# A change to a kernel

A Trainium2 kernel in Tile for eight cores. Each change is traced through the code before it is run; then its result is given, and at the end why.

## The inputs

From the reference program:

~~~python
D_MODEL = 1024
BATCH = 1
SEQ = 256
DEPTH = 2
MIX_WIDTH = D_MODEL // 2
N_BRANCH = 3
A_WIDTH = MIX_WIDTH
A_BLOCKS = 8
A_BLOCK = A_WIDTH // A_BLOCKS
A_CONV = 4
A_C = 8.0
B_HEADS = 4
B_DK = MIX_WIDTH // B_HEADS
B_DV = MIX_WIDTH // B_HEADS
B_WIDTH = B_HEADS * B_DV
B_CONV = 4
B_CHUNK = 64
C_HEADS = 4
C_DV = MIX_WIDTH // C_HEADS
C_DK = C_DV // 2
C_WIDTH = C_HEADS * C_DV
C_RANK = 16
C_TAU = 16.0
C_CHUNK = 64
FFN_HIDDEN = -(-(8 * D_MODEL) // (3 * 256)) * 256
IN_SPLITS = (
    A_WIDTH, A_WIDTH,
    3 * B_HEADS * B_DK, B_WIDTH, B_HEADS, B_HEADS,
    C_HEADS * C_DK, C_HEADS * C_DK, C_WIDTH, C_RANK, C_WIDTH,
    N_BRANCH * D_MODEL,
)
IN_WIDTH = sum(IN_SPLITS)
kernel_name = "hybrid_rglru_gdn_gla_deepnorm"
~~~

The reference program's inputs, by name, type and shape, before any split over the cores:

~~~text
x: bfloat16 [1, 256, 1024]
w_in: bfloat16 [2, 1024, 7704]
a_conv_w: bfloat16 [2, 4, 512]
a_conv_b: bfloat16 [2, 512]
a_w_r: bfloat16 [2, 8, 64, 64]
a_b_r: bfloat16 [2, 512]
a_w_i: bfloat16 [2, 8, 64, 64]
a_b_i: bfloat16 [2, 512]
a_lambda: bfloat16 [2, 512]
b_conv_w: bfloat16 [2, 4, 1536]
b_a_log: bfloat16 [2, 4]
b_dt_bias: bfloat16 [2, 4]
b_norm_w: bfloat16 [2, 128]
c_w_g2: bfloat16 [2, 16, 256]
c_b_g2: bfloat16 [2, 256]
c_norm_w: bfloat16 [2, 128]
gate_b: bfloat16 [2, 3072]
w_branch: bfloat16 [2, 3, 512, 1024]
w_out: bfloat16 [2, 1024, 1024]
ln1_g: bfloat16 [2, 1024]
ln1_b: bfloat16 [2, 1024]
ffn_w1: bfloat16 [2, 1024, 2816]
ffn_w3: bfloat16 [2, 1024, 2816]
ffn_w2: bfloat16 [2, 2816, 1024]
ln2_g: bfloat16 [2, 1024]
ln2_b: bfloat16 [2, 1024]
~~~

## The kernel

This version passes the check below. Parts that the changes do not touch are left out, as marked.

~~~python
import math
from concourse import mybir
import concourse.bass as bass
AF = mybir.ActivationFunctionType
ALU = mybir.AluOpType
BF = mybir.dt.bfloat16
F32 = mybir.dt.float32
I32 = mybir.dt.int32
U8 = mybir.dt.uint8
GROUPS = [list(range(8))]
L = 2
ALPHA = (2.0 * L) ** 0.25
C8 = ("core_a", "core_b", "hbm")
C4 = ("core_b", "hbm")
NEG = -1.0e30
LNEXP = "natural_log_exp_and_others"
SILU = "silu_and_others"
def input_shard_spec():
    return {
        "w_branch": (None, None, None, C8),
        "w_out": (None, None, C8),
        "ffn_w1": (None, None, C8),
        "ffn_w3": (None, None, C8),
        "ffn_w2": (None, None, C8),
        "a_conv_w": (None, None, C4),
        "a_conv_b": (None, C4),
        "a_b_r": (None, C4),
        "a_b_i": (None, C4),
        "a_lambda": (None, C4),
        "a_w_r": (None, C4, None, None),
        "a_w_i": (None, C4, None, None),
        "b_a_log": (None, C4),
        "b_dt_bias": (None, C4),
        "c_w_g2": (None, None, C4),
        "c_b_g2": (None, C4),
    }
def kernel(tc, ins, outs):
    nc = tc.nc
    out = outs[0]
    pid = nc.partition_id()
    spid = pid
    h4 = spid % 4
    s2 = spid // 4
    import contextlib
    st = contextlib.ExitStack()
    with st:
# ... lines 47 to 52 left out
        def T(shape, dt=F32, name="t"):
            cnt[0] += 1
            if in_layer[0] == "arm":
                sz = (4 if dt in (F32, I32) else 2)
                for d in shape[1:]:
                    sz *= d
                sz = -(-sz // 256) * 256 if sz > 64 else 64
                name = "arm%d" % sz
                k = occ.get(name, 0)
                occ[name] = k + 1
                if sz == 1024:
                    k %= 30
                return pool.tile(shape, dt, name="%s_%d" % (name, cnt[0]), tag="%s@%d" % (name, k))
            if in_layer[0]:
                k = occ.get(name, 0)
                occ[name] = k + 1
                if name in ("u1", "u3", "fth", "tg_"):
                    k %= 2
                return pool.tile(shape, dt, name="%s_%d" % (name, cnt[0]), tag="%s@%d" % (name, k))
            if name in ("xt", "xT", "y", "gth"):
                k = {"xt": 0, "xT": 0}.get(name, occ.setdefault(name, 0))
                occ[name] = occ.get(name, 0) + 1
                if name == "y":
                    k %= 2
                if name == "gth":
                    k = 0
                return pool.tile(shape, dt, name="%s_%d" % (name, cnt[0]), tag="%s@%d" % ({"xt": "mT"}.get(name, name), k))
            return pool.tile(shape, dt, name="%s_%d" % (name, cnt[0]))
        def PS(dt=F32, hold=False):
            cnt[0] += 1
            if hold:
                return psp.tile([128, 512], F32, name="ph_%d" % cnt[0], tag="psh")
            pk[0] += 1
            return psp.tile([128, 512 if dt == F32 else 1024], dt, name="ps_%d" % cnt[0], tag="ps%d" % (pk[0] % 5))
        def PG(i):
            cnt[0] += 1
            return psp.tile([128, 512], F32, name="pg_%d" % cnt[0], tag="pg%d" % i)
        V, A, G, PE, SP = nc.vector, nc.scalar, nc.gpsimd, nc.tensor, nc.sync
        mm = PE.matmul
        xt = T([128, 2, 1024], BF, "xt")
        A.dma_start(out=xt[:], in_=ins["x"][0].rearrange("(b p) f -> p b f", p=128))
        w_in = ins["w_in"]
        wm = []
        wg = []
        wbr, wout, w1, w3, w2 = [], [], [], [], []
        def col(l, off, n):
            return w_in[l][:, bass.ds(off, n)].rearrange("(k p) c -> p k c", p=128)
        for l in range(L):
            m = T([128, 8, 656], BF, "wm")
            wm.append(m)
            g_ = T([128, 8, 384], BF, "wg")
            wg.append(g_)
            wbr.append(T([128, 12, 128], BF, "wbr"))
            wout.append(T([128, 8, 128], BF, "wout"))
            w1.append(T([128, 8, 352], BF, "w1"))
            w3.append(T([128, 8, 352], BF, "w3"))
            w2.append(T([128, 8, 3, 128], BF, "w2"))
        def load_win(l):
            m = wm[l]
            SP.dma_start(out=m[:, :, 128:256], in_=col(l, 1536 + h4 * 128 - s2 * 1536, 128))
            SP.dma_start(out=m[:, :, 640:656], in_=col(l, 3072 + s2 * 1032, 16))
            SP.dma_start(out=m[:, :, 0:128], in_=col(l, 1024 + h4 * 128 + s2 * 2568, 128))
            SP.dma_start(out=m[:, :, 256:384], in_=col(l, 2048 + h4 * 128 + s2 * 2072, 128))
            SP.dma_start(out=m[:, :, 384:512], in_=col(l, 2560 + h4 * 128 - s2 * 2048, 128))
            SP.dma_start(out=m[:, :, 512:576], in_=col(l, 3080 + h4 * 64, 64))
            SP.dma_start(out=m[:, :, 576:640], in_=col(l, 3336 + h4 * 64, 64))
        def load_gates(l):
            for i in range(3):
                SP.dma_start(out=wg[l][:, :, i * 128:(i + 1) * 128], in_=col(l, 4632 + i * 1024 + spid * 128, 128))
        def load_rest(l):
            SP.dma_start(out=wbr[l][:], in_=ins["w_branch"][l].rearrange("g (t p) d -> p (g t) d", p=128))
            SP.dma_start(out=wout[l][:], in_=ins["w_out"][l].rearrange("(t p) d -> p t d", p=128))
            SP.dma_start(out=w1[l][:], in_=ins["ffn_w1"][l].rearrange("(t p) d -> p t d", p=128))
            SP.dma_start(out=w3[l][:], in_=ins["ffn_w3"][l].rearrange("(t p) d -> p t d", p=128))
            v = ins["ffn_w2"][l].rearrange("(r q) d -> q r d", q=352)
            SP.dma_start(out=w2[l][:, :, 0, :], in_=v[0:128])
            SP.dma_start(out=w2[l][:, :, 1, :], in_=v[128:256])
            SP.dma_start(out=w2[l][0:96, :, 2, :], in_=v[256:352])
        rows = T([128, 128], BF, "rows")
        G.memset(rows[:], 0.0)
        prow = {}
        nrow = [0]
        def addrows(name, n, src):
            r = nrow[0]
            prow[name] = r
            A.dma_start(out=rows[r:r + n, 0:src.shape[-1]], in_=src)
            nrow[0] += n
        load_win(0)
        for l in range(L):
            addrows(("bconv", l), 12, ins["b_conv_w"][l].rearrange("t (j c) -> t j c", j=3)[:, :, bass.ds(h4 * 128, 128)])
        addrows("aconv", 8, ins["a_conv_w"].rearrange("l t c -> (l t) c"))
        for n in ("a_conv_b", "a_b_r", "a_b_i", "a_lambda", "b_norm_w", "c_norm_w", "c_b_g2"):
            addrows(n, 2, ins[n][:, :])
        addrows("gate_b", 6, ins["gate_b"].rearrange("l (i d) -> (l i) d", i=3)[:, bass.ds(spid * 128, 128)])
        for n in ("ln1_g", "ln1_b", "ln2_g", "ln2_b"):
            addrows((n, "own"), 2, ins[n][:, bass.ds(spid * 128, 128)])
        rows2 = T([64, 128], BF, "rows2")
        prow2 = {}
        for i, (n, l) in enumerate((("ln1_g", 0), ("ln1_b", 0), ("ln2_g", 0), ("ln2_b", 0), ("ln1_g", 1), ("ln1_b", 1), ("ln2_g", 1), ("ln2_b", 1))):
            prow2[(n, l)] = i * 8
            A.dma_start(out=rows2[i * 8:(i + 1) * 8, :], in_=ins[n][l].rearrange("(k c) -> k c", k=8))
        xo = T([128, 2, 128], BF, "xo")
        A.dma_start(out=xo[:], in_=ins["x"][0].rearrange("(b p) f -> p b f", p=128)[:, :, bass.ds(spid * 128, 128)])
        alog = T([128, 2], BF, "alog")
        A.dma_start(out=alog[:], in_=ins["b_a_log"].rearrange("l o -> o l").broadcast_to([128, 2]))
        dtb = T([128, 2], BF, "dtb")
        A.dma_start(out=dtb[:], in_=ins["b_dt_bias"].rearrange("l o -> o l").broadcast_to([128, 2]))
        wr = T([128, L, 128], BF, "wr")
        wi = T([128, L, 128], BF, "wi")
        G.memset(wr[:], 0.0)
        G.memset(wi[:], 0.0)
        for j in range(2):
            A.dma_start(out=wr[j * 64:(j + 1) * 64, :, j * 64:(j + 1) * 64], in_=ins["a_w_r"][:, j].rearrange("l i j -> i l j"))
            A.dma_start(out=wi[j * 64:(j + 1) * 64, :, j * 64:(j + 1) * 64], in_=ins["a_w_i"][:, j].rearrange("l i j -> i l j"))
        wg2 = T([16, L, 64], BF, "wg2")
        A.dma_start(out=wg2[:], in_=ins["c_w_g2"].rearrange("l r k -> r l k"))
        load_gates(0)
        load_rest(0)
        load_win(1)
        gbrow = T([2, 1024], BF, "gbrow")
        A.dma_start(out=gbrow[0:1, :], in_=ins["ln2_g"][1:2, :])
        A.dma_start(out=gbrow[1:2, :], in_=ins["ln2_b"][1:2, :])
        identf = T([128, 128], F32, "identf")
        G.memset(identf[:], 0.0)
        G.affine_select(out=identf[:], in_=identf[:], pattern=[[-1, 128]], compare_op=ALU.not_equal, fill=1.0, base=0, channel_multiplier=1)
        identb = T([128, 128], BF, "identb")
        V.tensor_copy(out=identb[:], in_=identf[:])
        onesf = T([128, 256], F32, "onesf")
        V.memset(onesf[:], 1.0)
        onesb = T([128, 128], BF, "onesb")
        V.memset(onesb[:], 1.0)
        zb = T([128, 128], BF, "zb")
        G.memset(zb[:], 0.0)
        m_ji = T([128, 128], BF, "m_ji")
        G.affine_select(out=m_ji[:], in_=zb[:], pattern=[[1, 128]], compare_op=ALU.is_gt, fill=NEG, base=0, channel_multiplier=-1)
        m_at = T([128, 128], BF, "m_at")
        G.affine_select(out=m_at[:], in_=zb[:], pattern=[[1, 128]], compare_op=ALU.is_ge, fill=NEG, base=0, channel_multiplier=-1)
        m_jj = T([128, 3, 128], BF, "m_jj")
        m_aa = T([128, 3, 128], BF, "m_aa")
        for b in range(2):
            V.tensor_copy(out=m_jj[:, b, :], in_=m_ji[:])
            V.tensor_copy(out=m_aa[:, b, :], in_=m_at[:])
# ... lines 195 to 197 left out
        G.affine_select(out=triu[:], in_=onesf[:, 0:128], pattern=[[1, 128]], compare_op=ALU.is_ge, fill=0.0, base=0, channel_multiplier=-1)
        mk8 = T([128, 128], U8, "mk8")
        V.tensor_copy(out=mk8[:], in_=triu[:])
        bd = T([128, 128], F32, "bd")
        G.affine_select(out=bd[:].rearrange("p (b c) -> p b c", b=8), in_=onesf[:, 0:128].rearrange("p (b c) -> p b c", b=8), pattern=[[-16, 8], [0, 16]], compare_op=ALU.is_ge, fill=0.0, base=0, channel_multiplier=1)
        G.affine_select(out=bd[:].rearrange("p (b c) -> p b c", b=8), in_=bd[:].rearrange("p (b c) -> p b c", b=8), pattern=[[16, 8], [0, 16]], compare_op=ALU.is_ge, fill=0.0, base=15, channel_multiplier=-1)
        bdn = T([128, 128], F32, "bdn")
        V.tensor_scalar(out=bdn[:], in0=bd[:], scalar1=-1.0, scalar2=1.0, op0=ALU.mult, op1=ALU.add)
        bd2 = T([128, 2, 128], BF, "bd2")
        bdn2 = T([128, 2, 128], BF, "bdn2")
        id2 = T([128, 2, 128], BF, "id2")
        for b in range(2):
            V.tensor_copy(out=bd2[:, b, :], in_=bd[:])
            V.tensor_copy(out=bdn2[:, b, :], in_=bdn[:])
            V.tensor_copy(out=id2[:, b, :], in_=identb[:])
        eps6 = T([128, 1], F32, "eps6")
        V.memset(eps6[:], 1e-6)
        pt = PS(BF)
        PE.transpose(pt[:, 0:128], rows[:], identb[:])
        prm = T([128, 128], F32, "prm")
        V.tensor_copy(out=prm[:], in_=pt[:, 0:128])
        pt2 = PS(BF)
        PE.transpose(pt2[:, 0:64], rows2[:], identb[0:64, 0:64])
        lngb = T([128, 8, 8], BF, "lngb")
        V.tensor_copy(out=lngb[:], in_=pt2[:, 0:64].rearrange("p (w k) -> p k w", w=8))
        def P(name, off=0, n=128):
            return prm[0:n, prow[name] + off:prow[name] + off + 1]
        alogf = T([128, 2], F32, "alogf")
        A.activation(alogf[:], alog[:], AF.Exp)
        dtbf = T([128, 2], F32, "dtbf")
        V.tensor_copy(out=dtbf[:], in_=dtb[:])
        half = T([128, 128], F32, "half")
        V.tensor_scalar(out=half[:], in0=prm[:], scalar1=0.5, scalar2=None, op0=ALU.mult)
        def PH(name, off=0, n=128):
            return half[0:n, prow[name] + off:prow[name] + off + 1]
        xT = [T([128, 8, 256], BF, "xT"), None]
        for k in range(8):
            p = PS(BF)
            for b in range(2):
                PE.transpose(p[:, b * 128:(b + 1) * 128], xt[:, b, k * 128:(k + 1) * 128], identb[:])
            (V.tensor_copy if k % 2 else A.copy)(xT[0][:, k, :], p[:, 0:256])
        p = PS(BF)
        for b in range(2):
            PE.transpose(p[:, b * 128:(b + 1) * 128], xo[:, b, :], identb[:])
        xal = T([128, 256], F32, "xal")
        V.tensor_scalar(out=xal[:], in0=p[:, 0:256], scalar1=ALPHA, scalar2=None, op0=ALU.mult)
        act = {"bb": None, "since": [], "pre": None}
        def nosync(a, b):
            tc.add_manual_dep(a, b.name, mybir.DependencyInfo(mybir.DependencyClass.NoSync, mybir.DependencyReason.DATA), reason="table order")
        def _act_bb():
            bb = nc.cur_bb
            if act["bb"] is not bb:
                act.update(bb=bb, since=[], pre=None)
        def ACTV(*a, **k):
            _act_bb()
            ins = A.activation(*a, **k)
            if act["pre"] is not None:
                nosync(ins.ins, act["pre"])
            act["since"].append(ins.ins)
            return ins
        def table(name, after=()):
            _act_bb()
            p = A.preload_act_table_set(name)
            for q in act["since"]:
                nosync(p.ins, q)
            if act["pre"] is not None:
                nosync(p.ins, act["pre"])
            for q in after:
                nosync(p.ins, q.ins)
            act.update(since=[], pre=p.ins)
        table(LNEXP)
        sp4 = T([128, 2, L], F32, "sp4")
        nl = T([128, L], F32, "nl")
        V.tensor_scalar(out=nl[:], in0=prm[:, prow["a_lambda"]:prow["a_lambda"] + L], scalar1=-1.0, scalar2=None, op0=ALU.mult)
        ybuf = T([128, 256], BF, "ybuf")
        yac = T([128, 2, 256], BF, "yac")
# ... lines 274 to 276 left out
        def allgathers(*prs):
            with tc.collective(replica_groups=GROUPS, shared_outs=[d for d, _, _ in prs], sems=len(prs)) as cc:
                for sem, (d, s_, pat) in zip(cc.sems, prs):
                    cc.remote_dma_broadcast_einops(d, s_, remote_sem=sem, repeat=pat)
                for sem, (d, s_, pat) in zip(cc.sems, prs):
                    cc.wait_inc(sem, 16, acquire=[d])
        def allgather(dst, src, pat="R p f -> S p R f"):
            allgathers((dst, src, pat))
        def softplus_tiny(y, n, w):
            na = T([128, w], F32, "sp")
            V.scalar_tensor_tensor(out=na[0:n], in0=y, scalar=-1.0, in1=y, op0=ALU.mult, op1=ALU.min)
            e = T([128, w], F32, "sp")
            ACTV(e[0:n], na[0:n], AF.Exp)
            l1 = T([128, w], F32, "sp")
            ACTV(l1[0:n], e[0:n], AF.Ln, bias=1.0)
            r = T([128, w], F32, "sp")
            V.scalar_tensor_tensor(out=r[0:n], in0=y, scalar=0.0, in1=l1[0:n], op0=ALU.max, op1=ALU.add)
            return r
        sp = softplus_tiny(nl[:], 128, L)
        V.tensor_scalar(out=sp4[:, 0, :], in0=sp[:], scalar1=4.0, scalar2=None, op0=ALU.mult)
        V.tensor_scalar(out=sp4[:, 1, :], in0=sp[:], scalar1=-4.0, scalar2=None, op0=ALU.mult)
        table(SILU)
        dgb, dga = [], []
        dgb = [T([128, 3, 4, 128], BF, "dgb")] * L
        dga = [T([128, 4, 128], BF, "dga")] * L
        def make_dg(l):
            for j in (1, 0, 2):
                for t in range(4):
                    V.tensor_scalar(out=dgb[l][:, j, t, :], in0=identb[:], scalar1=P(("bconv", l), t * 3 + j), scalar2=None, op0=ALU.mult)
                if j == 1:
                    for t in range(4):
                        V.tensor_scalar(out=dga[l][:, t, :], in0=identb[:], scalar1=P("aconv", l * 4 + t), scalar2=None, op0=ALU.mult)
        make_dg(0)
        def proj(x, wt, c0, n, fold, ps=None, o=0, main=True, tail=True):
            if ps is None:
                ps = PS()
            if main:
                for k in range(8):
                    mm(ps[0:n, o:o + 256], lhsT=wt[:, k, c0:c0 + n], rhs=x[:, k, :], start=(k == 0), stop=(k == 7 and fold is None))
            if tail and fold is not None:
                crow = fold["crow"][id(wt)]
                mm(ps[0:n, o:o + 256], lhsT=crow[0:2, c0:c0 + n], rhs=fold["ms"][0:2, :], start=False, stop=True)
            return ps
        def evict(o, ps, fold, eng=None):
            if fold is None:
                (eng or V.tensor_copy)(o, ps)
            else:
                n = ps.shape[0]
                V.tensor_tensor(out=o, in0=ps, in1=fold["rs"][0:n, :], op=ALU.mult)
        crows = {}
        for l in range(L):
            for nm, wt, n in (("wm", wm, 656), ("wg", wg, 384), ("w1", w1, 352), ("w3", w3, 352)):
                if l == 0 and nm in ("wm", "wg"):
                    continue
                crows[id(wt[l])] = T([2, n], BF, "crow")
        def make_crow(which, wt, n):
            cr = crows[id(wt)]
            for c in range(0, n, 512):
                e = min(n, c + 512)
                ps = PS()
                for k in range(8):
                    mm(ps[0:2, 0:e - c], lhsT=lngb[:, k, which:which + 2], rhs=wt[:, k, c:e], start=(k == 0), stop=(k == 7))
                A.copy(cr[:, c:e], ps[0:2, 0:e - c])
        def conv_pe(buf, dg):
            ps = PS()
            for t in range(4):
                mm(ps[:, 0:256], lhsT=dg[:, t, :], rhs=buf[:, t:t + 256], start=(t == 0), stop=(t == 3))
            return ps
        def sig_exp(x, s=None):
            s = T([128, 256], F32, "sg") if s is None else s
            ACTV(s[:], x, AF.Exp, scale=-1.0)
            ACTV(s[:], s[:], AF.Ln, bias=1.0)
            ACTV(s[:], s[:], AF.Exp, scale=-1.0)
            return s
        def rmsgate(pso, gz, dst):
            sq = T([128, 256], BF, "rsq")
            ACTV(sq[:], pso, AF.Square)
            pss = PS()
            mm(pss[:, 0:256], lhsT=onesb[:], rhs=sq[:], start=True, stop=True)
            t = T([128, 256], F32, "rt")
            V.tensor_tensor(out=t[:], in0=pso, in1=gz[:], op=ALU.mult)
            lv = T([128, 256], F32, "rl")
            ACTV(lv[:], pss[:, 0:256], AF.Ln, scale=1.0 / 128, bias=eps6[:])
            rs = T([128, 256], F32, "rr")
            ACTV(rs[:], lv[:], AF.Exp, scale=-0.5)
            return V.tensor_tensor(out=dst, in0=t[:], in1=rs[:], op=ALU.mult)
        class Gates:
            def __init__(self, l, x, fold, pgs):
                self.l, self.x, self.fold = l, x, fold
                self.ps = pgs
                self.ops = []
                for i in range(3):
                    ps, o = self.ps[i // 2], (i % 2) * 256
                    for k in range(8):
                        self.ops.append((ps, o, i, k))
                    if fold is not None:
                        self.ops.append((ps, o, i, 8))
            def fill(self, n):
                for ps, o, i, k in self.ops[:n]:
                    if k < 8:
                        mm(ps[:, o:o + 256], lhsT=wg[self.l][:, k, i * 128:(i + 1) * 128], rhs=self.x[:, k, :], start=(k == 0), stop=(k == 7 and self.fold is None))
                    else:
                        mm(ps[:, o:o + 256], lhsT=self.fold["crow"][id(wg[self.l])][0:2, i * 128:(i + 1) * 128], rhs=self.fold["ms"][0:2, :], start=False, stop=True)
                self.ops = self.ops[n:]
            def finish(self, last=None):
                self.fill(99)
                with (tc.issue_after(last.ins) if last is not None else contextlib.nullcontext()):
                    self.evict()
            def evict(self):
                table(SILU)
                for i in (0, 2, 1):
                    src = self.ps[i // 2][:, (i % 2) * 256:(i % 2) * 256 + 256]
                    if self.fold is not None:
                        u = T([128, 256], F32, "ug")
                        evict(u[:], src, self.fold)
                        src = u[:]
                    ACTV(gth[:, i, :], src, AF.Tanh, scale=0.5, bias=PH("gate_b", self.l * 3 + i))
        def branch_b1(l, x, fold, pg1, pp):
            w = wm[l]
            dg = dgb[l]
            r = {}
            def silu_e(ps):
                xc = T([128, 256], F32, "xc")
                V.tensor_scalar(out=xc[:], in0=ps, scalar1=-80.0, scalar2=None, op0=ALU.max)
                return xc, sig_exp(xc[:])
# ... lines 402 to 408 left out
            def clamp(ps, xc=None):
                xc = T([128, 256], F32, "xc") if xc is None else xc
                V.tensor_scalar(out=xc[:], in0=ps, scalar1=-80.0, scalar2=None, op0=ALU.max)
                return xc
# ... lines 413 to 417 left out
            for b in range(2):
                for k in range(8):
                    mm(pcol[:, 4 + b * 2:6 + b * 2], lhsT=x[:, k, b * 128:(b + 1) * 128], rhs=wab[l][:, k, :], start=(k == 0), stop=(k == 7 and fold is None))
                if fold is not None:
                    mm(pcol[:, 4 + b * 2:6 + b * 2], lhsT=fold["ms"][0:2, b * 128:(b + 1) * 128], rhs=cab[:], start=False, stop=True)
            pcq = conv_pe(bufq, dg[:, 0])
            pcv = conv_pe(bufv, dg[:, 2])
            y4 = T([128, 4], F32, "y4")
            for b in range(2):
                sc = fold["cols"][:, b, 2:3] if fold is not None else 1.0
                V.tensor_scalar(out=y4[:, b:b + 1], in0=pcol[:, 4 + b * 2:5 + b * 2], scalar1=sc, scalar2=None, op0=ALU.mult)
                V.tensor_scalar(out=y4[:, 2 + b:3 + b], in0=pcol[:, 5 + b * 2:6 + b * 2], scalar1=sc, scalar2=dtbf[:, l:l + 1], op0=ALU.mult, op1=ALU.add)
# ... lines 430 to 437 left out
            def sumsq(t, i):
                sq = T([128, 256], BF, "sq")
                V.tensor_tensor(out=sq[:], in0=t[:], in1=t[:], op=ALU.mult)
                for b in range(2):
                    mm(pcol[:, i * 2 + b:i * 2 + b + 1], lhsT=sq[:, b * 128:(b + 1) * 128], rhs=onesb[:, 0:1], start=True, stop=True)
# ... lines 443 to 473 left out
            def scores(ps, t):
                mm(ps[:, 0:128], lhsT=k_[:, 0:128], rhs=t[:, 0:128], start=True, stop=True)
                mm(ps[:, 128:256], lhsT=k_[:, 128:256], rhs=t[:, 128:256], start=True, stop=True)
                mm(ps[:, 256:384], lhsT=k_[:, 0:128], rhs=t[:, 128:256], start=True, stop=True)
            def dec_mask(pa, m):
                mm(pa[:, 0:384], lhsT=identb[:], rhs=m[:].rearrange("p a b -> p (a b)"), start=True, stop=False)
            def dec_bc(pa, which, i):
                mm(pa[:, i * 128:(i + 1) * 128], lhsT=ccols[:, which, min(i, 1):min(i, 1) + 1].broadcast_to([128, 128]), rhs=identf[:], start=False, stop=(i == 2))
            def dec_exp(pa, e, i):
                ACTV(e[:, i * 128:(i + 1) * 128], pa[:, i * 128:(i + 1) * 128], AF.Exp, bias=ccols[:, 2, i % 2:i % 2 + 1])
# ... lines 484 to 517 left out
        def side_1(r):
            lnss, ccols, cg, NTb, pkk, e = (r[n] for n in ("lnss", "ccols", "cg", "NTb", "pkk", "e"))
            V.tensor_tensor(out=NTb[:, 2, :], in0=pkk[:, 256:384], in1=e[:, 256:384], op=ALU.mult)
            t = T([128, 2], F32, "c2")
            V.tensor_scalar(out=t[:], in0=lnss[:, 0:2], scalar1=-0.5, scalar2=-0.5 * math.log(128.0), op0=ALU.mult, op1=ALU.add)
            V.tensor_tensor(out=ccols[:, 1, :], in0=cg[:], in1=t[:], op=ALU.add)
            PE.transpose(r["ptn"][:, 256:384], NTb[:, 2, :], identb[:])
        def side_v1(r):
            v = T([128, 256], BF, "s")
            V.tensor_tensor(out=v[:], in0=r["xcv"][:], in1=r["sgv"][:], op=ALU.mult)
            return v
        def side_v2(r, v):
            rh, beta = r["rh"], r["beta"]
            ptv = PS(BF)
            for b in range(2):
                PE.transpose(ptv[:, b * 128:(b + 1) * 128], v[:, b * 128:(b + 1) * 128], identb[:])
            for b in range(2):
                ACTV(rh[:, b, :], ptv[:, b * 128:(b + 1) * 128], AF.Copy, scale=beta[:, b:b + 1])
        def side_z(r):
            V.scalar_tensor_tensor(out=r["gz"][:], in0=r["sgz"][:], scalar=P("b_norm_w", r["l"]), in1=r["zc"][:], op0=ALU.mult, op1=ALU.mult)
        def branch_b2(r, gates):
            Dn, Dt, X1, Ln_, rh, att = r["Dn"], r["Dt"], r["X1"], r["Ln_"], r["rh"], r["att"]
            def as3(p, a=2):
                return p[:, 0:a * 128].rearrange("p (a b) -> p a b", a=a)
            def prod(lhs, rhs, eng, acc=None, name="sqn"):
                ps = PS()
                for b in range(2):
                    mm(ps[:, b * 128:(b + 1) * 128], lhsT=lhs[:, b, :], rhs=rhs[:, b, :], start=True, stop=True)
                o = T([128, 2, 128], BF, name)
                if acc is not None:
                    V.tensor_tensor(out=o[:], in0=as3(ps), in1=acc[:], op=ALU.add)
                else:
                    eng(o[:], as3(ps))
                return o
            def vc(o, i):
                V.tensor_copy(out=o, in_=i)
            def wide(lhs, R):
                ps = PS()
                mm(ps[:, 0:128], lhsT=lhs[:, 0, :], rhs=R[:, 0, :], start=True, stop=True)
                mm(ps[:, 128:384], lhsT=lhs[:, 1, :], rhs=R[:, 1:3, :].rearrange("p a b -> p (a b)"), start=True, stop=True)
                return as3(ps, 3)
# ... lines 559 to 581 left out
            M = prod(TDt, Ln_, vc)
# ... lines 583 to 600 left out
            U = T([128, 3, 128], BF, "W3")
# ... lines 602 to 614 left out
        def branch_ac(l, x, fold, pp):
            w = wm[l]
            dg = dga[l]
            table(SILU)
            buf, ag = cbuf[:, 1], pp
            pc = conv_pe(buf, dg)
            xab = T([128, 256], BF, "xab")
            V.tensor_scalar(out=xab[:], in0=pc[:, 0:256], scalar1=P("a_conv_b", l), scalar2=None, op0=ALU.add)
            xaf = T([128, 256], F32, "xaf")
            ACTV(xaf[:], pc[:, 0:256], AF.Identity, bias=P("a_conv_b", l))
            sqg = T([128, 256], F32, "sqg")
            ACTV(sqg[:], ag[:], AF.Square)
# ... lines 627 to 629 left out
            psri = PS()
            mm(psri[:, 0:256], lhsT=wr[:, l, :], rhs=xab[:], start=True, stop=True)
            mm(psri[:, 256:512], lhsT=wi[:, l, :], rhs=xab[:], start=True, stop=True)
            thr = T([128, 256], F32, "thr")
            ACTV(thr[:], psri[:, 0:256], AF.Tanh, scale=0.5, bias=PH("a_b_r", l))
            thi = T([128, 256], F32, "thi")
            ACTV(thi[:], psri[:, 256:512], AF.Tanh, scale=0.5, bias=PH("a_b_i", l))
            V.tensor_scalar(out=sqg[:], in0=sqg[:], scalar1=0.044715, scalar2=1.0, op0=ALU.mult, op1=ALU.add)
            V.tensor_tensor(out=sqg[:], in0=sqg[:], in1=ag[:], op=ALU.mult)
# ... lines 639 to 643 left out
            pl = PS()
            mm(pl[0:64, 0:256], lhsT=wg2[:, l, :], rhs=gb[:], start=True, stop=True)
            xx = T([64, 256], F32, "xx")
            V.tensor_scalar(out=xx[:], in0=pl[0:64, 0:256], scalar1=P("c_b_g2", l, 64), scalar2=None, op0=ALU.add)
            na = T([64, 256], F32, "na")
            V.scalar_tensor_tensor(out=na[:], in0=xx[:], scalar=-1.0, in1=xx[:], op0=ALU.mult, op1=ALU.min)
            vb = cbuf[:, 0, 3:259]
            r2 = T([128, 256], F32, "r2")
            ACTV(r2[:], cbuf[:, 2, 3:259], AF.Silu)
            table(LNEXP)
            e = T([64, 256], F32, "e")
            ACTV(e[:], na[:], AF.Exp)
# ... lines 656 to 693 left out
            U = T([128, 2, 128], BF, "Uc")
# ... lines 695 to 697 left out
            gz = T([128, 256], F32, "gzc")
            G.tensor_scalar(out=gz[:], in0=r2[:], scalar1=P("c_norm_w", l), scalar2=None, op0=ALU.mult)
            pat = PS()
            mm(pat[:, 0:128], lhsT=kk[:, 0, :], rhs=qq[:, 0, :], start=True, stop=True)
# ... lines 702 to 722 left out
        def stats_send(z, gname, l, xdst):
            zg = T([128, 256], BF, "zg")
            V.tensor_scalar(out=zg[:], in0=z[:], scalar1=prm[:, prow[(gname + "_g", "own")] + l:prow[(gname + "_g", "own")] + l + 1], scalar2=None, op0=ALU.mult)
            zbt = T([128, 256], BF, "zbt")
            A.copy(zbt[:], z[:])
            sq = T([128, 256], BF, "zsq")
            ACTV(sq[:], z[:], AF.Square)
            pst = PS()
            for b in range(2):
                mm(pst[:, b:b + 1], lhsT=zbt[:, b * 128:(b + 1) * 128], rhs=onesb[:, 0:1], start=True, stop=True)
            for b in range(2):
                mm(pst[:, 2 + b:3 + b], lhsT=sq[:, b * 128:(b + 1) * 128], rhs=onesb[:, 0:1], start=True, stop=True)
            sts = T([128, 4], F32, "sts")
            V.tensor_copy(out=sts[:], in_=pst[:, 0:4])
            sta = T([128, 8, 4], F32, "sta")
            allgathers((xdst[:], zg[:], "R p f -> S p R f"), (sta[:], sts[:], "R p f -> S p R f"))
            return sta
# ... lines 740 to 756 left out
        def ms_rows(colsb):
            pm = PS()
            for b in range(2):
                mm(pm[0:2, b * 128:(b + 1) * 128], lhsT=colsb[:, b, 0:2], rhs=identb[:], start=True, stop=True)
            ms = T([2, 256], BF, "ms")
            A.copy(ms[:], pm[0:2, 0:256])
            return ms
        def fold_state(sta):
            cols, colsb = stats_cols(sta)
            ms = ms_rows(colsb)
            pr = PS()
            for b in range(2):
                mm(pr[:, b * 128:(b + 1) * 128], lhsT=cols[:, b, 2:3].broadcast_to([128, 128]), rhs=identf[:], start=True, stop=True)
            rs = T([128, 256], F32, "rs")
            V.tensor_copy(out=rs[:], in_=pr[:, 0:256])
            return {"rs": rs, "ms": ms, "cols": cols, "crow": crows}
        def own_norm(z, fold, gname, l, pool=False):
            xn = T([128, 256], F32, "xn")
            xa_ = T([128, 256], F32, "xa_")
            o = prow[(gname + "_g", "own")] + l
            ob = prow[(gname + "_b", "own")] + l
            pr = PS()
            for b in range(2):
                mm(pr[:, b * 128:(b + 1) * 128], lhsT=fold["cols"][:, b, 0:1].broadcast_to([128, 128]), rhs=identf[:], start=True, stop=True)
            if pool:
                A.copy(xn[:], pr[:, 0:256])
                G.tensor_tensor(out=xn[:], in0=xn[:], in1=z[:], op=ALU.add)
                E = G
            else:
                V.tensor_tensor(out=xn[:], in0=z[:], in1=pr[:, 0:256], op=ALU.add)
                E = V
            E.tensor_tensor(out=xn[:], in0=xn[:], in1=fold["rs"][:], op=ALU.mult)
            E.tensor_scalar(out=xa_[:], in0=xn[:], scalar1=alp[:, o:o + 1], scalar2=alp[:, ob:ob + 1], op0=ALU.mult, op1=ALU.add)
            return xa_
        alp = T([128, 128], F32, "alp")
        V.tensor_scalar(out=alp[:], in0=prm[:], scalar1=ALPHA, scalar2=None, op0=ALU.mult)
# ... lines 793 to 797 left out
        with tc.manual_schedule(engines={mybir.EngineType.PE, mybir.EngineType.DVE, mybir.EngineType.Activation}):
            for l in range(L):
# ... lines 800 to 803 left out
                pp = T([128, 256], F32, "pp")
                V.tensor_scalar(out=wab[l][:, :, 0:1], in0=wm[l][:, :, bass.ds(640 + h4, 1)], scalar1=-1.0, scalar2=None, op0=ALU.mult)
                V.tensor_copy(out=wab[l][:, :, 1:2], in_=wm[l][:, :, bass.ds(644 + h4, 1)])
                if l > 0:
                    cr = crows[id(wm[l])]
                    V.tensor_scalar(out=cab[:, 0:1], in0=cr[0:2, bass.ds(640 + h4, 1)], scalar1=-1.0, scalar2=None, op0=ALU.mult)
                    V.tensor_copy(out=cab[:, 1:2], in_=cr[0:2, bass.ds(644 + h4, 1)])
                pend = []
                for i, c in ((1, 128), (0, 0), (2, 256), (3, 384)):
                    ps = proj(x, wm[l], c, 128, fold, tail=False)
                    pend.append((i, c, ps))
                    if i == 1 and l > 0:
                        continue
                    if i == 0 and l > 0:
                        fold = fold_state(sta)
                    for i_, c_, ps_ in pend:
                        proj(x, wm[l], c_, 128, fold, ps=ps_, main=False)
                        evict(cbuf[:, i_, 3:259] if i_ < 3 else pp[:], ps_[:, 0:256], fold, A.copy if i_ in (0, 3) else None)
                    pend = []
                if l > 0:
                    xal = own_norm(z2, fold, "ln2", l - 1, pool=True)
                    for wt in (wbr, wout, w1, w3, w2):
                        G.tensor_copy(out=wt[1][:].rearrange("p a b -> p (a b)")[0:1, 0:1] if wt is not w2 else w2[1][0:1, 0, 0, 0:1], in_=fold["rs"][0:1, 0:1])
                    load_rest(1)
                with tc.If(pid < 4) as cmp:
                    in_layer[0] = "arm"
                    r = branch_b1(l, x, fold, pgs[1], pp)
                    saved = dict(occ)
                with cmp.Else():
                    keep = {k: v for k, v in occ.items() if not k.startswith("arm")}
                    occ.clear()
                    for k in list(saved):
                        if k.startswith("arm"):
                            occ[k] = saved[k]
                    occ.update(keep)
                    occ["arm1024"] = 0
                    branch_ac(l, x, fold, pp)
                    saved2 = dict(occ)
                in_layer[0] = True
                if l == 0:
                    pass
                ya = T([128, 3, 8, 256], BF, "hT")[:, 0:2].rearrange("p a (c b) f -> p (a c) b f", b=2)
                allgather(ya, yac[:], "R p b f -> S p R b f")
                with tc.If(pid < 4) as cmp:
# ... lines 848 to 856 left out
                allgather(yb[:], ybuf[:])
                tg = []
                for gi in (0, 2):
                    ps = PS()
                    for t in range(4):
                        mm(ps[:, 0:256], lhsT=wbr[l][:, gi * 4 + t, :], rhs=ya[:, 4 + t, gi // 2, :], start=(t == 0), stop=(t == 3))
                    o = T([128, 256], F32, "tg")
                    V.scalar_tensor_tensor(out=o[:], in0=gth[:, gi, :], scalar=1.0, in1=ps[:, 0:256], op0=ALU.add, op1=ALU.mult)
                    tg.append(o)
                V.tensor_tensor(out=tg[0][:], in0=tg[0][:], in1=tg[1][:], op=ALU.add)
                ps = PS()
                for t in range(4):
                    mm(ps[:, 0:256], lhsT=wbr[l][:, 4 + t, :], rhs=yb[:, t, :], start=(t == 0), stop=(t == 3))
                V.scalar_tensor_tensor(out=tg[1][:], in0=gth[:, 1, :], scalar=1.0, in1=ps[:, 0:256], op0=ALU.add, op1=ALU.mult)
                mg = T([128, 256], BF, "mg")
                mgi = V.tensor_tensor(out=mg[:], in0=tg[0][:], in1=tg[1][:], op=ALU.add)
                mT = T([128, 8, 256], BF, "mT")
                allgather(mT[:], mg[:])
                table(LNEXP, [mgi])
                make_crow(l * 4, w1[l], 352)
                ps = PS()
                for k in range(8):
                    mm(ps[:, 0:256], lhsT=wout[l][:, k, :], rhs=mT[:, k, :], start=(k == 0), stop=(k == 7))
                z = T([128, 256], F32, "z")
                V.scalar_tensor_tensor(out=z[:], in0=ps[:, 0:256], scalar=0.5, in1=xal[:], op0=ALU.mult, op1=ALU.add)
                x1T = T([128, 8, 256], BF, "x1T")
                sta = stats_send(z, "ln1", l, x1T)
                make_crow(l * 4, w3[l], 352)
                occ["hT"] = 0
                hT = T([128, 3, 8, 256], BF, "hT")
                pf = []
                f1 = {"crow": crows}
                xal1 = None
                hbs = []
                for b in range(3):
                    n = 128 if b < 2 else 96
                    ps1 = proj(x1T, w1[l], b * 128, n, f1, tail=False)
                    if b == 0:
                        f1 = fold_state(sta)
                        table(SILU)
                        if l == 0:
                            G.tensor_copy(out=wg[1][0:1, 0, 0:1], in_=f1["rs"][0:1, 0:1])
                            load_gates(1)
                    ps3 = proj(x1T, w3[l], b * 128, n, f1, tail=False)
                    for ps, wt in ((ps1, w1[l]), (ps3, w3[l])):
                        proj(x1T, wt, b * 128, n, f1, ps=ps, main=False)
                    u1 = T([128, 256], F32, "u1")
                    evict(u1[0:n], ps1[0:n, 0:256], f1)
                    th = T([128, 256], F32, "fth")
                    ACTV(th[0:n], u1[0:n], AF.Silu)
                    hb = T([128, 256], BF, "hb")
                    V.tensor_tensor(out=hb[0:n], in0=th[0:n], in1=ps3[0:n, 0:256], op=ALU.mult)
                    hbs.append((hT[0:n, b], hb[0:n], "R p f -> S p R f"))
                    if b == 0:
                        xal1 = own_norm(z, f1, "ln1", l)
                table(LNEXP)
                allgathers(*hbs)
                if l < L - 1:
                    make_crow(l * 4 + 2, wm[l + 1], 656)
                    make_dg(l + 1)
                ps = PS()
                for b in range(3):
                    n = 128 if b < 2 else 96
                    for r_ in range(8):
                        mm(ps[:, 0:256], lhsT=w2[l][0:n, r_, b, :], rhs=hT[0:n, b, r_, :], start=(b == 0 and r_ == 0), stop=(b == 2 and r_ == 7))
                z2 = T([128, 256], F32, "z2f")
                V.tensor_tensor(out=z2[:], in0=ps[:, 0:256], in1=f1["rs"][:], op=ALU.mult)
                V.tensor_tensor(out=z2[:], in0=z2[:], in1=xal1[:], op=ALU.add)
                if l < L - 1:
                    in_layer[0] = False
                    xT[l + 1] = T([128, 8, 256], BF, "xT")
                    in_layer[0] = True
                    sta = stats_send(z2, "ln2", l, xT[l + 1])
                    make_crow(l * 4 + 2, wg[l + 1], 384)
                    fold = {"crow": crows}
                else:
                    occ["x1T"] = 0
                    zT = T([128, 8, 256], BF, "x1T")
                    sta = stats_send(z2, "ln2", l, zT)
                    cols = None
                    pss = []
                    for b in range(2):
                        for hf in range(2):
                            ps = PS()
                            pss.append((b, hf, ps))
                            mm(ps[:, 0:512], lhsT=zb[:], rhs=wm[1][:, 0, 0:512], start=True, stop=False)
                            for r_ in range(4):
                                mm(ps[:, r_ * 128:(r_ + 1) * 128], lhsT=zT[:, hf * 4 + r_, b * 128:(b + 1) * 128], rhs=identb[:], start=False, stop=False)
                    cols, colsb = stats_cols(sta)
                    ms = ms_rows(colsb)
                    occ["yb"] = 0
                    ot = T([128, 2, 1024], BF, "yb")
                    for b, hf, ps in pss:
                        mm(ps[:, 0:512], lhsT=ms[0:2, b * 128:(b + 1) * 128], rhs=gbrow[0:2, hf * 512:(hf + 1) * 512], start=False, stop=True)
                        o = ot[:, b, hf * 512:(hf + 1) * 512]
                        if hf:
                            V.tensor_scalar(out=o, in0=ps[:, 0:512], scalar1=cols[:, b, 2:3], scalar2=None, op0=ALU.mult)
                        else:
                            ACTV(o, ps[:, 0:512], AF.Copy, scale=cols[:, b, 2:3])
                        (SP if hf else A).dma_start(out=out[0][b * 128:(b + 1) * 128, hf * 512:(hf + 1) * 512], in_=o)
~~~

## The check

Each version is built for the chip and then run in the instruction-level simulator with its race detector on. The run must end, and the outputs must be finite and agree with the reference within bounds. A version can fail by a data race, a semaphore race, a deadlock, NaN or inf, wrong values, a read of memory that it has not written, or a refusal by the build. The simulator fills memory that was never written with NaN and refuses most reads of bytes that still belong to an earlier tile. Tile gives a tile its slot at its first write; tiles of one tag take their slots in the order in which the code first writes them, while other ready work may be reordered; a deadlock over slots is found when the kernel is built.

## Change 1, to the kernel above

~~~diff
--- before.py
+++ after.py
@@ -90,7 +90,7 @@
         V, A, G, PE, SP = nc.vector, nc.scalar, nc.gpsimd, nc.tensor, nc.sync
         mm = PE.matmul
         xt = T([128, 2, 1024], BF, "xt")
-        A.dma_start(out=xt[:], in_=ins["x"][0].rearrange("(b p) f -> p b f", p=128))
+        SP.dma_start(out=xt[:], in_=ins["x"][0].rearrange("(b p) f -> p b f", p=128))
         w_in = ins["w_in"]
         wm = []
         wg = []
@@ -135,43 +135,55 @@
         def addrows(name, n, src):
             r = nrow[0]
             prow[name] = r
-            A.dma_start(out=rows[r:r + n, 0:src.shape[-1]], in_=src)
+            SP.dma_start(out=rows[r:r + n, 0:src.shape[-1]], in_=src)
             nrow[0] += n
-        load_win(0)
+        def wcol(l, i):
+            m = wm[l]
+            SP.dma_start(out=(m[:, :, 128:256], m[:, :, 640:656], m[:, :, 0:128], m[:, :, 256:384], m[:, :, 384:512], m[:, :, 512:576], m[:, :, 576:640])[i], in_=(
+                col(l, 1536 + h4 * 128 - s2 * 1536, 128), col(l, 3072 + s2 * 1032, 16), col(l, 1024 + h4 * 128 + s2 * 2568, 128),
+                col(l, 2048 + h4 * 128 + s2 * 2072, 128), col(l, 2560 + h4 * 128 - s2 * 2048, 128), col(l, 3080 + h4 * 64, 64), col(l, 3336 + h4 * 64, 64))[i])
+        wcol(0, 0)
         for l in range(L):
             addrows(("bconv", l), 12, ins["b_conv_w"][l].rearrange("t (j c) -> t j c", j=3)[:, :, bass.ds(h4 * 128, 128)])
         addrows("aconv", 8, ins["a_conv_w"].rearrange("l t c -> (l t) c"))
-        for n in ("a_conv_b", "a_b_r", "a_b_i", "a_lambda", "b_norm_w", "c_norm_w", "c_b_g2"):
+        for n in ("a_conv_b", "a_b_r", "a_b_i", "a_lambda"):
+            addrows(n, 2, ins[n][:, :])
+        wcol(0, 1)
+        for n in ("b_norm_w", "c_norm_w", "c_b_g2"):
             addrows(n, 2, ins[n][:, :])
         addrows("gate_b", 6, ins["gate_b"].rearrange("l (i d) -> (l i) d", i=3)[:, bass.ds(spid * 128, 128)])
         for n in ("ln1_g", "ln1_b", "ln2_g", "ln2_b"):
             addrows((n, "own"), 2, ins[n][:, bass.ds(spid * 128, 128)])
-        rows2 = T([64, 128], BF, "rows2")
-        prow2 = {}
-        for i, (n, l) in enumerate((("ln1_g", 0), ("ln1_b", 0), ("ln2_g", 0), ("ln2_b", 0), ("ln1_g", 1), ("ln1_b", 1), ("ln2_g", 1), ("ln2_b", 1))):
-            prow2[(n, l)] = i * 8
-            A.dma_start(out=rows2[i * 8:(i + 1) * 8, :], in_=ins[n][l].rearrange("(k c) -> k c", k=8))
-        xo = T([128, 2, 128], BF, "xo")
-        A.dma_start(out=xo[:], in_=ins["x"][0].rearrange("(b p) f -> p b f", p=128)[:, :, bass.ds(spid * 128, 128)])
+        wcol(0, 2)
         alog = T([128, 2], BF, "alog")
-        A.dma_start(out=alog[:], in_=ins["b_a_log"].rearrange("l o -> o l").broadcast_to([128, 2]))
+        SP.dma_start(out=alog[:], in_=ins["b_a_log"].rearrange("l o -> o l").broadcast_to([128, 2]))
         dtb = T([128, 2], BF, "dtb")
-        A.dma_start(out=dtb[:], in_=ins["b_dt_bias"].rearrange("l o -> o l").broadcast_to([128, 2]))
+        SP.dma_start(out=dtb[:], in_=ins["b_dt_bias"].rearrange("l o -> o l").broadcast_to([128, 2]))
         wr = T([128, L, 128], BF, "wr")
         wi = T([128, L, 128], BF, "wi")
         G.memset(wr[:], 0.0)
         G.memset(wi[:], 0.0)
         for j in range(2):
-            A.dma_start(out=wr[j * 64:(j + 1) * 64, :, j * 64:(j + 1) * 64], in_=ins["a_w_r"][:, j].rearrange("l i j -> i l j"))
-            A.dma_start(out=wi[j * 64:(j + 1) * 64, :, j * 64:(j + 1) * 64], in_=ins["a_w_i"][:, j].rearrange("l i j -> i l j"))
+            SP.dma_start(out=wr[j * 64:(j + 1) * 64, :, j * 64:(j + 1) * 64], in_=ins["a_w_r"][:, j].rearrange("l i j -> i l j"))
+            SP.dma_start(out=wi[j * 64:(j + 1) * 64, :, j * 64:(j + 1) * 64], in_=ins["a_w_i"][:, j].rearrange("l i j -> i l j"))
+        wcol(0, 3)
+        wcol(0, 4)
         wg2 = T([16, L, 64], BF, "wg2")
-        A.dma_start(out=wg2[:], in_=ins["c_w_g2"].rearrange("l r k -> r l k"))
+        SP.dma_start(out=wg2[:], in_=ins["c_w_g2"].rearrange("l r k -> r l k"))
+        wcol(0, 5)
+        wcol(0, 6)
+        rows2 = T([64, 128], BF, "rows2")
+        for i, n in enumerate(("ln1_g", "ln1_b", "ln2_g", "ln2_b")):
+            SP.dma_start(out=rows2[i * 16:(i + 1) * 16, :], in_=ins[n].rearrange("l (k c) -> (l k) c", k=8))
+        xo = T([128, 2, 128], BF, "xo")
+        SP.dma_start(out=xo[:], in_=ins["x"][0].rearrange("(b p) f -> p b f", p=128)[:, :, bass.ds(spid * 128, 128)])
         load_gates(0)
         load_rest(0)
-        load_win(1)
+        for i in range(3):
+            wcol(1, i)
         gbrow = T([2, 1024], BF, "gbrow")
-        A.dma_start(out=gbrow[0:1, :], in_=ins["ln2_g"][1:2, :])
-        A.dma_start(out=gbrow[1:2, :], in_=ins["ln2_b"][1:2, :])
+        SP.dma_start(out=gbrow[0:1, :], in_=ins["ln2_g"][1:2, :])
+        SP.dma_start(out=gbrow[1:2, :], in_=ins["ln2_b"][1:2, :])
         identf = T([128, 128], F32, "identf")
         G.memset(identf[:], 0.0)
         G.affine_select(out=identf[:], in_=identf[:], pattern=[[-1, 128]], compare_op=ALU.not_equal, fill=1.0, base=0, channel_multiplier=1)
@@ -219,7 +231,7 @@
         pt2 = PS(BF)
         PE.transpose(pt2[:, 0:64], rows2[:], identb[0:64, 0:64])
         lngb = T([128, 8, 8], BF, "lngb")
-        V.tensor_copy(out=lngb[:], in_=pt2[:, 0:64].rearrange("p (w k) -> p k w", w=8))
+        V.tensor_copy(out=lngb[:].rearrange("p k (l w) -> p w l k", l=2), in_=pt2[:, 0:64].rearrange("p (w l k) -> p w l k", w=4, l=2))
         def P(name, off=0, n=128):
             return prm[0:n, prow[name] + off:prow[name] + off + 1]
         alogf = T([128, 2], F32, "alogf")
@@ -295,7 +307,6 @@
         sp = softplus_tiny(nl[:], 128, L)
         V.tensor_scalar(out=sp4[:, 0, :], in0=sp[:], scalar1=4.0, scalar2=None, op0=ALU.mult)
         V.tensor_scalar(out=sp4[:, 1, :], in0=sp[:], scalar1=-4.0, scalar2=None, op0=ALU.mult)
-        table(SILU)
         dgb, dga = [], []
         dgb = [T([128, 3, 4, 128], BF, "dgb")] * L
         dga = [T([128, 4, 128], BF, "dga")] * L
@@ -370,10 +381,14 @@
                     for k in range(8):
                         self.ops.append((ps, o, i, k))
                     if fold is not None:
+                        if i == 0:
+                            self.ops.append((None, 0, 0, 0))
                         self.ops.append((ps, o, i, 8))
             def fill(self, n):
                 for ps, o, i, k in self.ops[:n]:
-                    if k < 8:
+                    if ps is None:
+                        make_crow((self.l - 1) * 4 + 2, wg[self.l], 384)
+                    elif k < 8:
                         mm(ps[:, o:o + 256], lhsT=wg[self.l][:, k, i * 128:(i + 1) * 128], rhs=self.x[:, k, :], start=(k == 0), stop=(k == 7 and self.fold is None))
                     else:
                         mm(ps[:, o:o + 256], lhsT=self.fold["crow"][id(wg[self.l])][0:2, i * 128:(i + 1) * 128], rhs=self.fold["ms"][0:2, :], start=False, stop=True)
@@ -822,8 +837,9 @@
                     pend = []
                 if l > 0:
                     xal = own_norm(z2, fold, "ln2", l - 1, pool=True)
-                    for wt in (wbr, wout, w1, w3, w2):
+                    for wt in (wg, wbr, wout, w1, w3, w2):
                         G.tensor_copy(out=wt[1][:].rearrange("p a b -> p (a b)")[0:1, 0:1] if wt is not w2 else w2[1][0:1, 0, 0, 0:1], in_=fold["rs"][0:1, 0:1])
+                    load_gates(1)
                     load_rest(1)
                 with tc.If(pid < 4) as cmp:
                     in_layer[0] = "arm"
@@ -874,6 +890,7 @@
                 allgather(mT[:], mg[:])
                 table(LNEXP, [mgi])
                 make_crow(l * 4, w1[l], 352)
+                make_crow(l * 4, w3[l], 352)
                 ps = PS()
                 for k in range(8):
                     mm(ps[:, 0:256], lhsT=wout[l][:, k, :], rhs=mT[:, k, :], start=(k == 0), stop=(k == 7))
@@ -881,7 +898,11 @@
                 V.scalar_tensor_tensor(out=z[:], in0=ps[:, 0:256], scalar=0.5, in1=xal[:], op0=ALU.mult, op1=ALU.add)
                 x1T = T([128, 8, 256], BF, "x1T")
                 sta = stats_send(z, "ln1", l, x1T)
-                make_crow(l * 4, w3[l], 352)
+                if l == 0:
+                    for c in (256, 384, 512, 576):
+                        G.tensor_copy(out=wm[1][0:1, 0, c:c + 1], in_=x1T[0:1, 0, 0:1])
+                    for i in (3, 4, 5, 6):
+                        wcol(1, i)
                 occ["hT"] = 0
                 hT = T([128, 3, 8, 256], BF, "hT")
                 pf = []
@@ -894,9 +915,6 @@
                     if b == 0:
                         f1 = fold_state(sta)
                         table(SILU)
-                        if l == 0:
-                            G.tensor_copy(out=wg[1][0:1, 0, 0:1], in_=f1["rs"][0:1, 0:1])
-                            load_gates(1)
                     ps3 = proj(x1T, w3[l], b * 128, n, f1, tail=False)
                     for ps, wt in ((ps1, w1[l]), (ps3, w3[l])):
                         proj(x1T, wt, b * 128, n, f1, ps=ps, main=False)
@@ -927,7 +945,6 @@
                     xT[l + 1] = T([128, 8, 256], BF, "xT")
                     in_layer[0] = True
                     sta = stats_send(z2, "ln2", l, xT[l + 1])
-                    make_crow(l * 4 + 2, wg[l + 1], 384)
                     fold = {"crow": crows}
                 else:
                     occ["x1T"] = 0
~~~

### Trace

1. Diff in order.
   - The input DMAs of `xt`, `rows`, `alog`, `dtb`, `wr`, `wi`, `wg2`, `rows2`, `xo` and `gbrow` move from A to SP.
   - `load_win(0)` becomes seven `wcol(0, i)` calls interleaved with them. `load_win(1)` becomes `wcol(1, 0..2)`.
   - `rows2` is filled by four 16-row DMAs, and `prow2` is dropped. The `lngb` copy gets 4-D views.
   - One `table(SILU)` before `dgb` is removed.
   - `Gates` gains a marker op that calls `make_crow(2, wg[1], 384)`. The call after `stats_send(z2, ...)` is removed.
   - `load_gates(1)` moves from the layer 0 FFN to the start of layer 1, behind a G copy into `wg[1]`.
   - `make_crow(l * 4, w3[l], 352)` moves ahead of the `wout` product.
   - `wcol(1, 3..6)` follows the layer 0 `x1T` exchange, behind four one-element G copies.

2. Does `wcol` keep each column pair? Entry 0 is 128:256 from 1536; 1 is 640:656 from 3072; 2 is 0:128 from 1024; 3 is 256:384 from 2048; 4 is 384:512 from 2560; 5 is 512:576 from 3080; 6 is 576:640 from 3336. Each offset expression equals that in `load_win`. The widths are 128, 16, 128, 128, 128, 64, 64, together 656. Layer 0 calls 0, 1, 2, 3, 4, 5, 6, so `wm[0]` is complete.

3. Do the parameter rows shift? The `addrows` order is still bconv 12+12, aconv 8, then `a_conv_b`, `a_b_r`, `a_b_i`, `a_lambda`, `b_norm_w`, `c_norm_w`, `c_b_g2` at 2 each, gate_b 6, and four pairs. The split of the name loop does not reorder it. The total is 24+8+14+6+8 = 60 rows, under 128. The `rows` memset on G still precedes the DMAs in the code, and Tile tracks that overlap whatever engine issues the DMA.

4. Does `lngb` keep its meaning? Tensor i fills rows i\*16 to i\*16+15 in order (l, k), so a transposed column is w\*16 + l\*8 + k. The input view `(w l k)` with w=4, l=2 gives k=8. The output view `p k (l w)` with l=2 has w=4, so it writes `lngb[p, k, l*4 + w]`. Sample: ln2_g of layer 1 is w=2, l=1, k=3; it comes from column 43 and lands at k=3, index 6, where the old list placed ln2_g of layer 1. `make_crow(2, ...)` reads indices 2 and 3, which are ln2_g and ln2_b of layer 0.
   The views have a partition dim and three free dims, which fits the 4-D operand form that the Trainium skill's SBUF page describes. VectorE may read PSUM at any element-aligned address. Rows 0, 16, 32, 48 cover all 64 that the transpose reads.

5. Is anything in `wm[1]` read before its late pieces arrive? In layer 0 the G copies write columns 256, 384, 512, 576 of partition 0, k 0, from `x1T`, which `stats_send` has acquired. The DMAs then overwrite the same bytes, a write-after-write in this code order. The first whole read is `make_crow(l * 4 + 2, wm[l + 1], 656)` after `allgathers(*hbs)`, later in the code. `wab` reads two columns within 640:656, loaded by `wcol(1, 1)`. The four ranges 256:384, 384:512, 512:576, 576:640 close the gap. G touches only SBUF here.

6. `wg[1]`: the first write is now the G copy at l=1, from `fold["rs"]`. At that point `fold = fold_state(sta)` has run, since i == 0 comes second in the projection loop. `load_gates(1)` follows and writes 3 × 128 = 384 columns. The removed `make_crow` was the only printed earlier reader, and the gate products sit after the `pid < 4` block starts. So no read precedes the DMA in the code.

7. Marker op, l=0: `fold is None`, so nothing is added. l=1, i=0: ops k=0..7, the marker, then the k=8 op; i=1 and i=2 have 9 each, 28 in all. `fill(99)` drains them. The marker has `ps is None` and is tested before `k < 8`, so its k=0 does no harm. It runs 8 matmuls over 384 columns into one `PS()` tile, and `A.copy` fills all 384 columns of the crow, which the k=8 ops for i=0, 1, 2 then read. The index `(1 - 1) * 4 + 2` = 2 matches the old call.

8. Does `make_crow` break the open gate group in `ps[0]`? Its output is a `ps%d` tile, a different bank from `pg0`. The PSUM page of the Trainium skill limits the `first_mm` clear to one 2 KiB bank, so the i=0 partial sum keeps its bits. The i=1 group starts in the same bank only after the i=0 group's k=8 op, in PE order.

9. Is the crow written on both kinds of core? The fill runs wherever a `Gates` object is drained. The construction lies in lines left out (848 to 856), so its position is not visible. All eight cores need their own `gth` slice, so each arm must drain the 28 ops, and the marker always precedes the reader in that same list. The crow is a tile named outside the arms, as `gth` is.

10. PSUM slots: could the extra `PS()` in an arm take a tag whose tile is still live? Tags repeat every five calls, so a live tile would need four other allocations inside its span already. In the printed `prod` and `wide` each tile is evicted by the same helper. Parts of `branch_b2` are left out, so longer spans there cannot be examined. The `A.copy` sits at the fill point in Activation order and depends only on PE work before it, so it forms no cycle by itself.

11. Moved `w3` crow: the order was w1 crow, `wout` ps, `pst`, w3 crow; it is now w1 crow, w3 crow, ps, pst. Each is evicted at once, and the count up to `ps1` is unchanged. `w3[1]` comes from `load_rest(1)`, earlier in layer 1. With the wg crow gone before layer 1, the i=1 and i=0 projection tiles and the `pm` and `pr` of `fold_state` keep the same distances from one another, so that shift alone cannot create an overlap.

12. Removed `table(SILU)`: between it and the arms only `A.copy` runs on Activation. `branch_ac` opens with its own `table(SILU)`, and `branch_b1` uses Exp and Ln, which `LNEXP` holds. The ScalarE page says that the compiler places a load before each activation that needs one, so the preload was only ordering for speed. `act["since"]` now keeps the softplus activations only until `_act_bb` resets it at the first `ACTV` or `table` in an arm, so they add no edges.

13. Weighing: data mapping, write-before-read and bank separation all hold in the printed lines. The riskiest new access is the crow of `wg[1]` computed inside the conditional arms. It is closed by the marker standing directly before the first k=8 op, and by `wg[1]` being loaded in full before the arms. What remains is the five-tag rotation in the unprinted part of `branch_b2`, with no printed line pointing to a clash. The forecast is a pass.

Verdict before the run: it passes the check (chance of passing: 75 in 100).

### Result

The version passed the check.

## Why change 1 passed

A near version read memory that it had not written, or went out of bounds:

~~~text
concourse.bass_interp.WorkerFailure: Worker process crashed during simulation: 1 (exit code 1), 2 (exit code 1), 3 (exit code 1), 4 (exit code 1), 5 (exit code 1), 6 (exit code 1), 7 (exit code 1), 8 (exit code 1)
Worker 1 raised RuntimeError: Attempt to read data for sbuf tensor wm_9_116 (id: 14) accessed memory that's partially uninitialized
(The other workers' errors are in this exception's `raised`, and on stderr.)
~~~

From that version to this one (the hunks that bear on the fault; 6 others are left out):

~~~diff
--- before.py
+++ after.py
@@ -894,5 +899,9 @@
                 x1T = T([128, 8, 256], BF, "x1T")
                 sta = stats_send(z, "ln1", l, x1T)
-                make_crow(l * 4, w3[l], 352)
+                if l == 0:
+                    for c in (256, 384, 512, 576):
+                        G.tensor_copy(out=wm[1][0:1, 0, c:c + 1], in_=x1T[0:1, 0, 0:1])
+                    for i in (3, 4, 5, 6):
+                        wcol(1, i)
                 occ["hT"] = 0
                 hT = T([128, 3, 8, 256], BF, "hT")
~~~

The change splits the layer 1 input weights. `for i in range(3): wcol(1, i)` loads columns 128:256, 640:656 and 0:128 of `wm[1]`, 272 of 656. The other 384, columns 256:640, come only from `for i in (3, 4, 5, 6): wcol(1, i)` after `sta = stats_send(z, "ln1", l, x1T)`. That is where the change could most easily have broken.

Among the differing lines, the near version lacks that second loop, and no printed hunk changes the first load. Its message says sbuf tensor `wm_9_116` is "partially uninitialized". Counting the `T` calls (xt, then seven weight tiles for layer 0) makes number 9 the `wm` of layer 1, if `cnt` starts at 0. The message does not name the reader. Likely it is `make_crow(l * 4 + 2, wm[l + 1], 656)`, whose first chunk reads columns 0:512 while 256:512 was never written.

In the passing version the second loop stands earlier in the code than that read, and Tile orders the read after the DMAs. The G copies write one element at columns 256, 384, 512 and 576 from `x1T`, so they hold the DMAs back; they do not fill the columns. The rule, every byte written before its first read, comes from the check and the message.

The trace in hindsight. The forecast was right. Step 5 decided it: it names the four late ranges, the first whole read and the order between them. Step 13 ranks the `wg[1]` crow as riskiest instead, but that does not undo step 5. One sentence of step 10 is false: `prod` evicts its tile, but `wide` ends in `return as3(ps, 3)`, a view of the PSUM tile that is read only in lines left out, so that tile's span cannot be examined. The recounts hold: 656 columns, 60 parameter rows, 28 gate ops, `lngb` index 6.

Steps 9 and 10 rested on left-out lines (where `Gates` is built, and the PSUM tags in `branch_b2`), and step 12 partly on those of `branch_b1`. The pass settles these for the simulator only; a chip run is not run.

To carry over. When a weight load is split into an early and a late part, add up the column ranges of both parts and check that the late part is issued before the first reader of the whole tile.
